# A change to a kernel

A Trainium2 kernel in raw Bass. Each change is traced through the code before it is run; then its result is given, and at the end why.

## The inputs

From the reference program:

~~~python
D_MODEL = 1024
BATCH = 1
SEQ = 1024
DEPTH = 2
HEAD_DIM = 64
A_HEADS = D_MODEL // 4 // HEAD_DIM
A_WIDTH = A_HEADS * HEAD_DIM
B_HEADS = D_MODEL // 2 // (2 * HEAD_DIM)
B_QK = B_HEADS * 2 * HEAD_DIM
B_V = B_HEADS * 2 * HEAD_DIM
C_WIDTH = D_MODEL // 4
MIX_WIDTH = A_WIDTH + B_V + C_WIDTH
IN_COLS = 3 * A_WIDTH + 2 * B_QK + B_V + 3 * C_WIDTH
SPLITS = (A_WIDTH, 2 * A_WIDTH, 3 * A_WIDTH,
          3 * A_WIDTH + B_QK, 3 * A_WIDTH + 2 * B_QK, 3 * A_WIDTH + 2 * B_QK + B_V,
          3 * A_WIDTH + 2 * B_QK + B_V + C_WIDTH, 3 * A_WIDTH + 2 * B_QK + B_V + 2 * C_WIDTH)
DILATED_PATTERNS = ((128, 1), (512, 4), (2048, 16))
Q_BLOCK = 128
CONV_WIDTH = 3
D_FF = ((8 * D_MODEL // 3 + 127) // 128) * 128
ROPE_THETA = 500000.0
ROPE_FRACTION = 4
NORM_EPS = 1e-6
SUBLN_EPS = 1e-5
kernel_name = "hybrid_dilated_diffattn_shortconv_block"
_drawn_inputs = setup_inputs
def setup_inputs(seed: int = 0) -> dict:
    key = jax.random.key(seed)
    ks = jax.random.split(key, 16)
    def nrm(k, shape, scale):
        return jax.random.normal(k, shape, jnp.float32) * scale
    return {
        "x": nrm(ks[0], (BATCH, SEQ, D_MODEL), 1.0),
        "positions": jnp.tile(jnp.arange(SEQ, dtype=jnp.int32)[None, :], (BATCH, 1)),
        "norm_mix_g": 1.0 + nrm(ks[1], (DEPTH, D_MODEL), 0.05),
        "w_in": nrm(ks[2], (DEPTH, D_MODEL, IN_COLS), D_MODEL ** -0.5),
        "lambda_q1": nrm(ks[3], (DEPTH, HEAD_DIM), 0.1),
        "lambda_k1": nrm(ks[4], (DEPTH, HEAD_DIM), 0.1),
        "lambda_q2": nrm(ks[5], (DEPTH, HEAD_DIM), 0.1),
        "lambda_k2": nrm(ks[6], (DEPTH, HEAD_DIM), 0.1),
        "subln_g": 1.0 + nrm(ks[7], (DEPTH, 2 * HEAD_DIM), 0.05),
        "conv_mix_w": nrm(ks[8], (DEPTH, CONV_WIDTH, C_WIDTH), CONV_WIDTH ** -0.5),
        "w_out": nrm(ks[9], (DEPTH, MIX_WIDTH, D_MODEL), MIX_WIDTH ** -0.5),
        "norm_ffn_g": 1.0 + nrm(ks[10], (DEPTH, D_MODEL), 0.05),
        "w_up": nrm(ks[11], (DEPTH, D_MODEL, 2 * D_FF), D_MODEL ** -0.5),
        "conv_ffn_w": nrm(ks[12], (DEPTH, CONV_WIDTH, D_FF), CONV_WIDTH ** -0.5),
        "w_down": nrm(ks[13], (DEPTH, D_FF, D_MODEL), D_FF ** -0.5),
        "final_g": 1.0 + nrm(ks[14], (D_MODEL,), 0.05),
    }
def setup_inputs(seed=0):
    import zlib
    import numpy as np
    out = dict(_drawn_inputs(seed))
    spreads = {}
    factors = {}
    for name, (base, spread) in spreads.items():
        noise = np.random.default_rng([zlib.crc32(name.encode()), seed]).standard_normal(out[name].shape)
        drawn = base * np.exp(spread * noise) if base else spread * noise
        out[name] = __import__('jax').numpy.asarray(drawn.astype(out[name].dtype))
    for name, factor in factors.items():
        out[name] = (out[name] * factor).astype(out[name].dtype)
    return out
~~~

## The kernel

This version passes the check below. Parts that the changes do not touch are left out, as marked.

~~~python
import math
from contextlib import ExitStack
import numpy as np
import concourse.bass as bass
import concourse.mybir as mybir
P = 128
D_MODEL = 1024
SEQ = 1024
DEPTH = 2
HEAD_DIM = 64
A_UNITS = D_MODEL // 4 // P
B_UNITS = D_MODEL // 2 // P
# ... lines 13 to 15 left out
KT = D_MODEL // P
QB = SEQ // P
HALF = 512
# ... lines 19 to 32 left out
W_SLOTS = 2
PAIRS = F_TILES // 2
ADDS = (PAIRS - 1) * KT + 2 * KT
# ... lines 36 to 46 stand in the diff
W_BLOCKS = 2 * W_SLOTS
ROUNDED_BY_POOL = PRODUCTS + W_BLOCKS
F_SLOTS = 4
# ... lines 50 to 53 left out
V_SUBLN_SCALED = V_NEG_LAM + 1
LAY = V_SUBLN_SCALED + 1
V_FFN_G, V_NEXT_G = LAY, LAY + KT
# ... lines 57 to 79 left out
FINAL = ATTENDING - 1
EARLY, OPENED = (0, 1, 2), (3, 4)
LATE = (5, 6, 7)
LATE_ORDER = ((5, 0), (6, 0), (7, 0), (7, 1), (6, 1), (5, 1))
NARROW = "narrow"
OUT_TILES = EARLY + OPENED + (NARROW,) + LATE + (LATE[0],)
OUT_ORDER = OPENED + EARLY + LATE
# ... lines 87 to 89 left out
ATTENTION_TILES = len(PROJECTIONS) + len(OUT_TILES)
# ... lines 91 to 108 left out
def weight_plan():
    plan = []
    for layer in range(DEPTH):
# ... lines 112 to 128 left out
def weight_blocks():
    blocks, products, downs = [], 0, 0
# ... lines 131 to 140 left out
class Seen:
    def __init__(self):
        self.count = {}
    def __call__(self, semaphore, n=1):
        self.count[semaphore] = self.count.get(semaphore, 0) + n
        return self.count[semaphore]
def build(nc, x_t, positions, stream, vectors, first_g, rope, identity, causal, dilation, out_t):
# ... lines 148 to 151 left out
    plan, used_by_halves, blocks_used = weight_plan(), halves_used(), weight_blocks()
    blocks_of_layer = len(blocks_used)
    ctx = ExitStack()
    with ctx:
        def sbuf(name, shape, dtype=f32):
            return ctx.enter_context(nc.sbuf_tensor(name, shape, dtype))
        def sem(name):
            return ctx.enter_context(nc.semaphore(name))
# ... lines 160 to 166 left out
        q_next, k_next = sbuf("q_next", [P, SEQ]), sbuf("k_next", [P, SEQ])
        q_split, k_twice = shared(("q_split", [P, 2, SEQ], f32r), ("k_twice", [P, 2, SEQ], f32r))
        x_first, = shared(("x_first", [P, 2, KT // 2, HALF], f32))
# ... lines 170 to 175 left out
        _, x_second = shared(("below_second", [P, 6, KT // 2, 2, HALF], f32), ("x_second", [P, 2, KT // 2, HALF], f32))
# ... lines 177 to 179 left out
        x_blocks = {}
        for name in ("B22", "T3", "T2", "T4", "B11", "B21", "T1"):
            x_blocks[name] = (sbuf(name + "_hi", [P, KT // 2, HALF], f32r), sbuf(name + "_lo", [P, KT // 2, HALF], f32r))
        more_stage = sbuf("more_stage", [P, F_SLOTS - W_SLOTS, D_MODEL])
        eye, ones = sbuf("eye", [P, P]), sbuf("ones", [P, P])
# ... lines 185 to 189 left out
        total, share = total_share[:, 0, :, :], total_share[:, 1, :, :]
        head_sums = sbuf("head_sums", [P, 2, QB])
        factor = sbuf("factor", [P, 2])
# ... lines 193 to 200 stand in the diff
        shuffled, gated_x, gated_b = h[:, 5, :], h[:, 4, :], h[:, 5, :]
        turn_by = heads[:, 5, 0:2]
        lam, lam_exp = heads[:, 6, 0:2 * DEPTH], heads[:, 7, 0:2 * DEPTH]
        place, angle, turns = (heads[:, n, :] for n in range(2, 5))
        sine, cosine = heads[:, 0, :], heads[:, 1, :]
        squares = ((q_next[:, :], k_next[:, :], v_next[:, :], v_cur[:, :, :].rearrange("p b d -> p (b d)"),
                    padded[:, PAD:], prob[:, 0, 1, :], prob[:, 1, 0, :], prob[:, 1, 1, :]),
                   (q_next[:, :], k_next[:, :], heads[:, :, :].rearrange("p b d -> p (b d)"), rstd_all[:, :],
                    x_squares[:, :], more_x_squares[:, :], padded[:, PAD:]))
        final_heads = v_next[:, :].rearrange("p (b d) -> p b d", d=P)
        diagonal = squares[0][0]
        turned_groups = (padded[:, PAD:PAD + HALF], padded[:, PAD + HALF:])
        low, high = slice(0, HEAD_DIM), slice(HEAD_DIM, P)
        halves_of_t = (slice(0, HALF), slice(HALF, SEQ))
        def bank(b, n=1):
            return ps[:, b:b + n, :].rearrange("p b t -> p (b t)")
        PROJ, SCORE, TURNED, HEAD = 0, 2, 6, 7
        DOWN = SCORE + 2
        SPARE = SCORE + 2
# ... lines 220 to 225 stand in the diff
        def groups(i, dilated):
            return [(j, b, min(4, i + 1 - b)) for j in ((1, 0) if dilated else (0,)) for b in range(0, i + 1, 4)]
        def half_added(layer, m, t):
# ... lines 229 to 233 left out
        def gain_of(layer, column, m):
            return vec[:, layer, column + m:column + m + 1]
        stage_full = [sem(f"stage_full{s}") for s in range(F_SLOTS)]
        stage_free = sem("stage_free")
# ... lines 238 to 249 left out
        half_done, evac_done = sem("half_done"), sem("evac_done")
        down_done, add_done = sem("down_done"), sem("add_done")
        block_raw, block_hi, block_ready = sem("block_raw"), sem("block_hi"), sem("block_ready")
# ... lines 253 to 258 stand in the diff
        zeros_ready = sem("zeros_ready")
        diag_ready, spread_done, rstd_ready = sem("diag_ready"), sem("spread_done"), sem("rstd_ready")
        next_ready, hi_kept, cur_ready = sem("next_ready"), sem("hi_kept"), sem("cur_ready")
# ... lines 262 to 280 left out
        def made(layer, x, k):
            return layer * len(MADE) + MADE.index((x, k)) + 1
        def rounded(layer, x, k):
            return layer * len(ROUNDED) + ROUNDED.index((x, k)) + 1
        def rested(layer, x, k):
            return layer * len(RESTED) + RESTED.index((x, k)) + 1
        def raw(x, k):
            return x_raw[x][:, k, :] if x in x_raw else bank(CHAIN[k])
# ... lines 289 to 318 left out
        def _(sp):
            last_in = {}
            def load(n):
                layer, kind, which, s = plan[n]
                base, place = layer * LAYER_TILES, stages[s]
                if s in last_in:
                    sp.wait_ge(stage_free, last_in[s] + 1)
# ... lines 326 to 334 left out
                else:
                    columns = slice(which * P, (which + 1) * P)
                    rows = place.rearrange("p (u n) -> p u n", n=P)
# ... lines 338 to 347 left out
            def load_h(layer):
                for n, m in enumerate(MIX_ORDER + (FINAL,)):
# ... lines 350 to 356 left out
                    rows = slice(m * P, (m + 1) * P)
                    sp.dma_start(h[:, m, :], (saved_h if layer else x_t)[rows, :]).then_inc(h_back[m], 16)
            def load_x(t, m):
                rows = x_t[m * P:(m + 2) * P, halves_of_t[t]].rearrange("(k p) t -> p k t", p=P)
                sp.dma_start(h[:, m:m + 2, halves_of_t[t]], rows).then_inc(x_in[t][m // 2], 16)
            def load_tables(layer):
# ... lines 363 to 365 left out
                sp.wait_ge(stage_free, layer * len(plan) // DEPTH)
# ... lines 367 to 403 left out
        def _(pool):
            seen = Seen()
            tile, block_at = [0], [0]
            def split():
                layer, kind, _, s = plan[tile[0]]
                n = tile[0] - layer * (len(plan) // DEPTH)
                tile[0] += 1
                wide = slice(0, P * len(EARLY) if kind == NARROW else D_MODEL)
                pool.wait_ge(stage_full[s], seen(stage_full[s], 32 if kind == "out" else 16))
                if n >= W_SLOTS:
                    ahead = n - W_SLOTS if n < ATTENTION_TILES - 1 else n - 1
                    pool.wait_ge(half_done, layer * LAYER_HALVES + used_by_halves[ahead])
                elif layer:
# ... lines 417 to 419 left out
                pool.tensor_tensor(w_lo[:, s, wide], stage[:, s, wide], w_hi[:, s, wide].bitcast(f32), ALU.subtract)\
                    .then_inc(pool_seq, 1)
# ... lines 422 to 430 stand in the diff
                pool.tensor_tensor(out, a, b, op).then_inc(pool_seq, 1)
                pool.wait_ge(pool_seq, seen(pool_seq))
            def round_block(raw):
# ... lines 434 to 438 left out
                pool.tensor_copy(block_of(w_hi, block_at[0]), raw).then_inc(pool_seq, 1)
                pool.wait_ge(pool_seq, seen(pool_seq))
            def rest_of_block(raw):
# ... lines 442 to 445 left out
                pool.tensor_tensor(block_of(w_lo, n), raw, block_of(w_hi, n).bitcast(f32), ALU.subtract)\
                    .then_inc(pool_seq, 1)
                pool.wait_ge(pool_seq, seen(pool_seq))
                pool.sem_inc(block_ready, 1)
# ... lines 450 to 485 stand in the diff
                if rounded:
                    whole_block(a11)
                    whole_block(a22)
                else:
                    pool.sem_inc(block_raw, 2)
                    rest_of_block(a11)
                    rest_of_block(a22)
                combine(s1, a21, a22, ALU.add)
                if not rounded:
                    pool.sem_inc(block_raw, 1)
                combine(s3, a11, a21, ALU.subtract)
                combine(s2, s1, a11, ALU.subtract)
                if rounded:
                    whole_block(s1)
                    whole_block(s2)
                    pool.sem_inc(block_raw, 2)
                else:
                    pool.sem_inc(block_raw, 3)
# ... lines 504 to 508 left out
                pool.sem_inc(block_raw, 1)
                rest_of_block(s4)
                pool.sem_inc(stage_free, 2)
            def down_weights():
                tiles = staged(), staged()
                pool.sem_inc(block_raw, 4)
# ... lines 515 to 517 left out
                pool.sem_inc(stage_free, 2)
            def add_squares(rows, parts, m, other):
                combine(rows[m][:, parts], rows[m][:, parts], rows[other][:, parts], ALU.add)
            def sum_ffn(layer):
                rows = squares[1]
# ... lines 523 to 529 left out
                pool.sem_inc(pairs_ready, 1)
            def sum_last(t):
# ... lines 532 to 536 left out
                pool.sem_inc(pairs_ready, 1)
            def split_mix(layer, m):
# ... lines 539 to 545 left out
                pool.tensor_tensor(lo, h[:, m, :], hi.bitcast(f32), ALU.subtract).then_inc(mix_by_pool, 1)
# ... lines 547 to 552 left out
            for layer in range(DEPTH):
# ... lines 554 to 560 left out
                pool.wait_ge(half_done, layer * LAYER_HALVES + PROJECTED)
                for m in SPLIT_BY_POOL[1:]:
                    split_mix(layer, m)
# ... lines 564 to 569 stand in the diff
                        down_weights()
# ... lines 571 to 577 stand in the diff
        def _(pe):
            seen = Seen()
            tile, half, turned, block_at = [0], [0], [0], [0]
# ... lines 581 to 614 left out
            def out_rows(n, t, b, units, start, stop, between={}):
                s = slot_of(n)
                for u in units:
                    if u in between:
                        between[u]()
                    hi, lo = mixed[u]
                    ended = three_pass(bank(b), s, slice(u * P, (u + 1) * P), hi[:, halves_of_t[t]],
                                       lo[:, halves_of_t[t]], start and u == units[0], stop and u == units[-1])
                return ended
            def block_pass(out, n, w, hi, lo, start, stop):
                columns = slice(w * P, (w + 1) * P)
# ... lines 626 to 636 stand in the diff
                            pe.wait_ge(t1_lo_ready, fresh * KT // 2 + k + 1)
                        else:
                            pe.wait_ge(b_lo_ready, rested(fresh, x, k))
                    ended = block_pass(bank(b), n, k, hi[:, k, :], lo[:, k, :], k == 0, k == KT // 2 - 1)
# ... lines 641 to 664 stand in the diff
                    if x == "T3":
                        pe.wait_ge(first_kept, layer * F_TILES + f + 1)
                    elif x in earlier:
                        pe.wait_ge(combined, before + earlier[x])
                    product(x, b)
            def down(layer, pair):
                blocks = [next_block() for _ in range(4)]
                for m in range(KT):
                    if m % (KT // 2) == 0:
                        here = blocks[m // (KT // 2) * 2:][:2]
# ... lines 675 to 677 left out
                    if pair == 0 and m < 2:
                        pe.wait_ge(combined, PRODUCTS * (layer * F_TILES + 1))
# ... lines 680 to 687 left out
            def last_down(layer):
                blocks = [next_block() for _ in range(4)]
# ... lines 690 to 692 left out
                pe.wait_ge(block_ready, blocks[3] + 1)
                pe.wait_ge(mix_ready, (layer + 1) * F_TILES - 1)
                pe.wait_ge(add_done, half_added(layer, 0, 0) - 1)
                for f in range(2):
                    if f:
                        pe.wait_ge(mix_ready, (layer + 1) * F_TILES)
                    for m, b in enumerate(ROW_BANKS):
                        if f == 0 and b in ADDED_UP:
                            pe.wait_ge(combined, PRODUCTS * ((layer + 1) * F_TILES - 1) + ADDED_UP[b])
# ... lines 702 to 704 left out
                last = layer == DEPTH - 1
# ... lines 706 to 728 left out
            def sum_last_rows(layer):
                pe.wait_ge(partial_ready, seen(partial_ready))
                pe.wait_ge(squares_ready[1], KT * (2 * layer + 2))
                rows = [squares[1][p] for p in (0, OUT_ORDER.index(LATE_ORDER[4][0]), OUT_ORDER.index(LATE_ORDER[5][0]))]
                for b in range(QB // 2):
                    for row in rows:
                        ended = pe.matmul(ps[:, NORM[1], b:b + 1], row[:, HALF + b * P:HALF + (b + 1) * P], ones[:, 0:1],
                                          start=row is rows[0], stop=row is rows[-1])
                ended.then_inc(sum_done, 1)
            def spread(t):
                pe.wait_ge(diag_ready, seen(diag_ready))
                pe.matmul(bank(NORM[t]), ones[:, :], diagonal[:, halves_of_t[t]], start=True, stop=True)\
                  .then_inc(spread_done, 1)
# ... lines 742 to 797 left out
            def turn_group(g, i, dilated, layer, u, n):
                j, b0, blocks = groups(i, dilated)[n]
# ... lines 800 to 810 left out
            def attend_group(g, i, dilated, layer, u, n):
                j, b0, blocks = groups(i, dilated)[n]
# ... lines 813 to 909 left out
            def out_projection(layer):
# ... lines 911 to 935 left out
                between = {(7, 1): {4: lambda: sum_squares(0)}, (6, 1): {2: lambda: spread(0)}}
# ... lines 937 to 946 left out
            pe.matmul(ps[:, HEAD, 0:2 * DEPTH], ones[:, :], lam[:, :], start=True, stop=True).then_inc(lam_summed, 1)
# ... lines 948 to 964 left out
        def _(act):
# ... lines 966 to 972 left out
            def keep_rstd(norm, t):
                act.wait_ge(spread_done, 2 * norm + t + 1)
                act.activation(rstd_all[:, halves_of_t[t]], bank(NORM[t]), ACT.Copy).then_inc(rstd_ready, 1)
# ... lines 976 to 982 left out
            def keep_first_product(layer, f):
                if f:
                    act.wait_ge(value_ready, layer * F_TILES + f)
                act.wait_ge(product_done, PRODUCTS * (layer * F_TILES + f) + 1)
                out = q_next[:, 0:HALF] if f else padded[:, PAD:PAD + HALF]
                act.activation(out, bank(STEADY[0][2]), ACT.Copy).then_inc(first_kept, 1)
            def prepare_ffn(layer):
# ... lines 990 to 994 left out
                def square_late(n):
                    m, t = LATE_ORDER[n]
# ... lines 997 to 1018 stand in the diff
                        act.wait_ge(add_done, half_added(layer, m, t))
                        if layer < DEPTH - 1:
                            head_tile(m, t, gain_of(layer, V_NEXT_G, m))
# ... lines 1022 to 1026 left out
            def keep_turned(g, i, dilated, n):
                size = groups(i, dilated)[n][2] * P
                act.wait_ge(turned_done, turned[0] + 1)
                act.activation(turned_groups[turned[0] % 2][:, 0:size], ps[:, TURNED, 0:size], ACT.Copy)\
                   .then_inc(turned_out, 1)
                turned[0] += 1
            def keep_v():
                act.wait_ge(v_turned, seen(v_turned))
                flat = v_cur[:, :, :].rearrange("p b d -> p (b d)")
                for t in range(2):
                    act.activation(flat[:, halves_of_t[t]], bank(IDLE[t]), ACT.Copy).then_inc(v_kept, 1)
            def keep_mix(layer, u):
                act.wait_ge(heads_turned, seen(heads_turned))
                by = 1.0 if u < A_UNITS else gain_of(layer, V_SUBLN_SCALED, 0)
# ... lines 1041 to 1050 left out
            def keep_first(layer):
                part = halves_of_t[0]
                act.wait_ge(first_rotated, 2 * layer + 1)
                act.activation(q_split[low, 0, part], q_next[low, part], ACT.Copy).then_inc(first_hi_kept, 1)
                act.activation(q_split[high, 1, part], q_next[high, part], ACT.Copy).then_inc(first_hi_kept, 1)
                act.wait_ge(first_rotated, 2 * layer + 2)
                act.activation(k_twice[high, 0, part], k_next[low, part], ACT.Copy).then_inc(first_hi_kept, 1)
                act.activation(k_twice[low, 1, part], k_next[high, part], ACT.Copy).then_inc(first_hi_kept, 1)
            def keep_q(attended, part=slice(0, SEQ)):
# ... lines 1060 to 1062 left out
                act.activation(q_split[low, 0, part], q_next[low, part], ACT.Copy).then_inc(hi_kept, 1)
                act.activation(q_split[high, 1, part], q_next[high, part], ACT.Copy).then_inc(hi_kept, 1)
            def cross_k(attended, part=slice(0, SEQ)):
                act.wait_ge(next_ready, 2 * attended + 2)
                act.activation(k_twice[high, 0, part], k_next[low, part], ACT.Copy).then_inc(hi_kept, 1)
                act.activation(k_twice[low, 1, part], k_next[high, part], ACT.Copy).then_inc(hi_kept, 1)
# ... lines 1069 to 1074 left out
            def keep_head(g, i, u):
# ... lines 1076 to 1078 left out
                if dilated:
                    for j in range(2):
                        act.activation(heads[:, i, HEAD_DIM * j:HEAD_DIM * (j + 1)],
                                       ps[:, HEAD, HEAD_DIM * j:HEAD_DIM * (j + 1)], ACT.Copy,
                                       scale=share[:, g % 2, j:j + 1]).then_inc(head_out, 1)
                else:
                    act.activation(heads[:, i, :], ps[:, HEAD, 0:P], ACT.Copy, scale=share[:, g % 2, 0:1])\
                       .then_inc(head_out, 1)
                    act.activation(ps[:, HEAD, P:2 * P], ps[:, HEAD, 0:P], ACT.Square,
                                   scale=share[:, g % 2, 0:1], accum_out=head_sums[:, u // FINAL, i:i + 1]).then_inc(head_out, 1)
            def split_second_channel(layer):
                act.wait_ge(half_done, layer * LAYER_HALVES + PROJECTED)
                act.wait_ge(conv_done, (layer + 1) * C_UNITS)
                act.activation(x_hi[:, C1, :], h[:, C1, :], ACT.Copy).then_inc(mix_hi_done, 1)
# ... lines 1093 to 1122 left out
            def conv_center(out, tap):
                act.wait_ge(gate_ready, seen(gate_ready))
                act.activation(out, padded[:, PAD:], ACT.Copy, scale=tap).then_inc(gate_used, 1)
            def round_blocks(count):
                for _ in range(count):
# ... lines 1128 to 1132 left out
                    act.activation(block_of(w_hi, at), raw_block(layer, n), ACT.Copy).then_inc(block_hi, 1)
# ... lines 1134 to 1184 left out
            for layer in range(DEPTH):
# ... lines 1186 to 1189 left out
                ahead = None
                for what, n in feed_forward():
# ... lines 1192 to 1198 left out
                    ahead = what
                prepare_next(layer)
        @block.vector
        def _(dve):
            seen = Seen()
            half, adds, sums = [0], [0], [0]
# ... lines 1205 to 1249 left out
            def partial(norm, t, first):
                part, rows = halves_of_t[t], squares[norm % 2]
                if first > 1:
                    dve.wait_ge(pairs_ready, {1: 1, 3: 2, 4: 3 + t}[norm])
                for m in range(first, KT):
                    dve.wait_ge(squares_ready[t], KT * norm + m + 1)
                    other = rows[m][:, part] if m < len(rows) else bank(LAST_SQUARES[t])
# ... lines 1257 to 1261 left out
            def roots(t):
# ... lines 1263 to 1266 left out
                blocks = [P, QB // 2, P]
# ... lines 1268 to 1304 left out
            def tops(layer, u, i):
                g, keys, dilated = step_of(layer, u, i), (i + 1) * P, u < A_UNITS
                mask = dilated_mask if dilated else causal_mask
                if g >= 2:
                    before = (layer, u, i - 1) if i else (layer, u - 1, QB - 1) if u else (layer - 1, FINAL, QB - 1)
# ... lines 1310 to 1348 left out
            def convolve(layer, channel):
# ... lines 1350 to 1352 left out
                for back in (1, 2):
                    dve.scalar_tensor_tensor(out[:, back:], gated_x[:, 0:SEQ - back], gain_of(layer, taps, 2 - back),
                                             out[:, back:], ALU.mult, ALU.add).then_inc(dve_seq, 1)
                    dve.wait_ge(dve_seq, seen(dve_seq))
            def gate_out(channel):
                dve.wait_ge(evac_done, half[0])
                dve.tensor_tensor(h[:, channel, :], gated_b, h[:, channel, :], ALU.mult).then_inc(conv_done, 1)
# ... lines 1360 to 1363 left out
            def rest_of_turned(layer, u, rounded, rested):
                dve.wait_ge(rounded, 2 * (layer + 1))
                for t in range(2):
                    dve.scalar_tensor_tensor(x_lo[:, u, halves_of_t[t]], bank(IDLE[t]),
                                             gain_of(layer, V_SUBLN_SCALED, 0),
                                             x_hi[:, u, halves_of_t[t]].bitcast(f32), ALU.mult, ALU.subtract)\
                       .then_inc(rested, 1)
# ... lines 1371 to 1470 left out
                        add_out(layer, m, t, banks[(2 * n + t) % 4])
                for n, (m, t) in enumerate(LATE_ORDER[:3]):
                    add_out(layer, m, t, PROJ + n % 2)
# ... lines 1474 to 1486 stand in the diff
                    dve.tensor_tensor(lo[:, k, :], raw(x, k), hi[:, k, :].bitcast(f32), ALU.subtract)\
                       .then_inc(b_lo_ready, 1)
                def add_late(n):
                    add_out(layer, *LATE_ORDER[n], PROJ + n % 2)
                partial(norm, 0, SUMMED_FFN)
                roots(0)
                add_late(3)
                dve.wait_ge(squares_ready[1], KT * norm + SUMMED_FFN + 1)
                dve.tensor_tensor(squares[1][0][:, HALF:], bank(LAST_SQUARES[1]), squares[1][0][:, HALF:], ALU.add)\
                   .then_inc(partial_ready, 1)
                dve.wait_ge(spread_done, 2 * norm + 1)
                for k in rows:
                    take("B11", k)
# ... lines 1500 to 1524 stand in the diff
                    for k in rows[1:]:
                        form(x, k, ahead, {"T3": "B12", "T2": "B11"}[x], {"T3": ALU.subtract, "T2": ALU.add}[x])
                        rest(x, k - 1)
                    form(after, 0, x, other, op)
# ... lines 1529 to 1545 stand in the diff
            def add_product(layer, f, n, other, b, out, kept=None, taken=False):
                if kept is not None:
                    dve.wait_ge(kept, layer * F_TILES + f + 1)
                else:
                    dve.wait_ge(combined, sums[0])
                dve.wait_ge(product_done, PRODUCTS * (layer * F_TILES + f) + n)
                if taken:
                    dve.scalar_tensor_tensor(out, bank(b), -1.0, other, ALU.mult, ALU.add).then_inc(combined, 1)
                else:
                    dve.tensor_tensor(out, bank(b), other, ALU.add).then_inc(combined, 1)
                sums[0] += 1
            def combine(layer, f):
                gates, ups = padded[:, PAD:], q_next[:, :]
                low_gates, high_gates, low_ups, high_ups = gates[:, 0:HALF], gates[:, HALF:], ups[:, 0:HALF], ups[:, HALF:]
                u2, u3 = low_gates, high_gates
                add_product(layer, f, 4, low_ups, 3, u2, first_kept)
                add_product(layer, f, 4, u2, 2, high_ups)
                add_product(layer, f, 5, u2, 0, u3)
                add_product(layer, f, 5, u3, 1, low_gates, taken=True)
                add_product(layer, f, 5, u3, 2, high_gates)
                dve.wait_ge(combined, sums[0])
                dve.sem_inc(gate_ready, 1)
                add_product(layer, f, 6, low_ups, 3, low_ups, first_kept)
                convolve_gates(layer, f)
                add_product(layer, f, 7, high_ups, 2, high_ups)
                dve.sem_inc(conv_ready, 1)
                value()
            def convolve_gates(layer, f):
                if f == 0:
                    dve.wait_ge(combined, sums[0])
                    dve.sem_inc(gate_ready, 1)
                dve.wait_ge(gate_used, seen(gate_used))
                for back in (1, 2):
                    tap = gain_of(layer, V_CONV_FFN + TAPS * f, TAPS - 1 - back)
                    dve.scalar_tensor_tensor(k_next[:, :], padded[:, PAD - back:PAD - back + SEQ], tap,
                                             k_next[:, :], ALU.mult, ALU.add).then_inc(dve_seq, 1)
                    dve.wait_ge(dve_seq, seen(dve_seq))
            def value():
                dve.wait_ge(silu_done, seen(silu_done))
                dve.wait_ge(combined, sums[0])
                dve.tensor_tensor(k_next[:, :], k_next[:, :], q_next[:, :], ALU.mult).then_inc(dve_seq, 1)
                dve.wait_ge(dve_seq, seen(dve_seq))
                dve.sem_inc(value_ready, 1)
            def value_rest(f):
                dve.wait_ge(hi_ready, seen(hi_ready))
                dve.tensor_tensor(mix_lo[f % 2], k_next[:, :], mix_hi[f % 2].bitcast(f32), ALU.subtract).then_inc(mix_ready, 1)
            def feed(layer):
                ahead = None
                for what, n in feed_forward():
# ... lines 1595 to 1607 left out
                    ahead = what
# ... lines 1609 to 1618 left out
            def last_norm():
                def out(t, rows):
                    for m in rows:
                        dve.scalar_tensor_tensor(h[:, m, halves_of_t[t]], h[:, m, halves_of_t[t]],
                                                 gain_of(DEPTH - 1, V_NEXT_G, m), bank(NORM[t]),
                                                 ALU.mult, ALU.mult).then_inc(out_ready, 1)
# ... lines 1625 to 1644 left out
            def angles():
# ... lines 1646 to 1648 left out
                dve.tensor_scalar(angle, angle, turn_by[:, 0:1], None, ALU.mult).then_inc(dve_seq, 1)
                dve.wait_ge(dve_seq, seen(dve_seq))
                dve.tensor_scalar(turns, angle, 1 / TWO_PI, None, ALU.mult).then_inc(dve_seq, 1)
                dve.wait_ge(dve_seq, seen(dve_seq))
                dve.tensor_scalar(turns, turns, ROUNDER, None, ALU.add).then_inc(dve_seq, 1)
                dve.wait_ge(dve_seq, seen(dve_seq))
                dve.tensor_scalar(turns, turns, -ROUNDER, None, ALU.add).then_inc(dve_seq, 1)
                dve.wait_ge(dve_seq, seen(dve_seq))
                for part in (TURN_A, TURN_B, TURN_C):
                    dve.scalar_tensor_tensor(angle, turns, -part, angle, ALU.mult, ALU.add).then_inc(dve_seq, 1)
# ... lines 1659 to 1661 left out
                dve.tensor_scalar(turns, angle, -1.0, None, ALU.mult).then_inc(dve_seq, 1)
# ... lines 1663 to 1729 left out
    for layer in range(DEPTH):
# ... lines 1731 to 1757 left out
    for layer in range(DEPTH):
# ... lines 1759 to 1791 left out
~~~

## The check

Each version is built for the chip and then run in the instruction-level simulator with its race detector on. The run must end, and the outputs must be finite and agree with the reference within bounds. A version can fail by a data race, a semaphore race, a deadlock, NaN or inf, wrong values, a read of memory that it has not written, or a refusal by the build. The simulator fills memory that was never written with NaN and refuses most reads of bytes that still belong to an earlier tile.

## Change 1, to the kernel above

~~~diff
--- before.py
+++ after.py
@@ -36,11 +36,13 @@
 SUMMED_FFN, SUMMED = 5, 6
 STEADY = (("A11", "B11", 0), ("A22", "T4", 1), ("S1", "T1", 2), ("S2", "T2", 3), ("S3", "T3", 0), ("A12", "B21", 3),
           ("S4", "B22", 2))
-FIRST = (("A11", "B11", 0), ("A12", "B21", 1), ("S4", "B22", 2), ("S3", "T3", 3), ("S2", "T2", 0), ("A22", "T4", 1),
-         ("S1", "T1", 2))
+FIRST = (("A11", "B11", 0), ("A12", "B21", 1), ("S4", "B22", 2), ("S3", "T3", 3), ("S2", "T2", 0), ("S1", "T1", 1),
+         ("A22", "T4", 2))
 PRODUCTS = len(STEADY)
-MADE = [(x, k) for x in ("B11", "B21", "B22", "B12", "T3", "T2", "T4") for k in range(D_MODEL // 2 // P)]
-ROUNDED = [(x, k) for x in ("B11", "B21", "B22", "T3", "T2", "T1", "T4") for k in range(D_MODEL // 2 // P)]
+MADE = [(x, k) for x in ("B11", "B21", "B22", "T3", "T2", "T4") for k in range(D_MODEL // 2 // P)]
+ROUNDED = [(x, k) for x in ("B11", "B21", "B22", "T3") for k in range(D_MODEL // 2 // P)]
+ROUNDED += [(x, k) for k in range(D_MODEL // 2 // P) for x in ("T2", "T1")]
+ROUNDED += [("T4", k) for k in range(D_MODEL // 2 // P)]
 RESTED = [(x, k) for x in ("B11", "B21", "B22", "T3", "T2", "T4") for k in range(D_MODEL // 2 // P)]
 LAYER_PRODUCTS = PRODUCTS * F_TILES
 HALF_TILE = D_MODEL // 2
@@ -193,8 +195,9 @@
         rs = sbuf("rs", [P, 3, QB])
         ps = ctx.enter_context(nc.psum_tensor("ps", [P, 8, HALF], f32))
         mix_hi, mix_lo = ([mix[:, f, n, :] for f in range(2)] for n in range(2))
-        x_raw = {"B11": x_first[:, 0, :, :], "B21": x_first[:, 1, :, :],
-                 "B12": x_second[:, 0, :, :], "T1": x_second[:, 1, :, :]}
+        x_raw = {"B11": x_first[:, 0, :, :], "B12": x_second[:, 0, :, :], "T1": x_second[:, 1, :, :]}
+        kept_b21, second_rstd = x_first[:, 1, :, :], k_next[:, 0:HALF]
+        early_sums = [x_second[:, 0, n, :] for n in range(3)]
         mixed = [(x_hi[:, u, :], x_lo[:, u, :]) for u in range(MIX_UNITS)]
         mixed[0] = (mix_for_tables[:, 0, :], mix_for_tables[:, 1, :])
         stages = [stage[:, n, :] for n in range(W_SLOTS)] + [more_stage[:, n, :] for n in range(F_SLOTS - W_SLOTS)]
@@ -220,6 +223,7 @@
         IDLE = (SCORE + 1, SCORE + 3)
         ROW_BANKS, RING = (4, 5, 6, 7, 0, 1, 3, 2), (4, 5, 0, 1)
         NORM, THIRD, LAST_SQUARES = (SCORE, SCORE + 1), (TURNED, HEAD), (TURNED, HEAD)
+        SPREAD_AGAIN = SCORE
         CHAIN = (4, 5, 6, 7)
         ADDED_UP = {0: 3, 1: 4, 3: 6, 2: 7}
         OPEN_BANKS = {OPENED[0]: (PROJ, PROJ + 1), OPENED[1]: (SCORE, SCORE + 2)}
@@ -253,6 +257,8 @@
         product_done, first_kept, combined = sem("product_done"), sem("first_kept"), sem("combined")
         xn_ready, b_hi_ready, b_lo_ready = sem("xn_ready"), sem("b_hi_ready"), sem("b_lo_ready")
         t1_made, t1_lo_ready = sem("t1_made"), sem("t1_lo_ready")
+        b21_kept, b12_scaled, b12_made = sem("b21_kept"), sem("b12_scaled"), sem("b12_made")
+        spread_again, second_kept = sem("spread_again"), sem("second_kept")
         tables_saved, tables_back = sem("tables_saved"), sem("tables_back")
         squares_ready, pairs_ready = [sem(f"squares_ready{t}") for t in range(2)], sem("pairs_ready")
         partial_ready, sum_done = sem("partial_ready"), sem("sum_done")
@@ -422,9 +428,10 @@
                 pool.wait_ge(pool_seq, seen(pool_seq))
                 pool.sem_inc(w_ready, 1)
                 pool.sem_inc(stage_free, 1)
-            def staged():
-                s = plan[tile[0]][3]
-                tile[0] += 1
+            def staged(ahead=None):
+                s = plan[tile[0] + (ahead or 0)][3]
+                if ahead is None:
+                    tile[0] += 1
                 pool.wait_ge(stage_full[s], seen(stage_full[s], 16))
                 return stages[s][:, 0:HALF_TILE], stages[s][:, HALF_TILE:]
             def combine(out, a, b, op):
@@ -450,36 +457,44 @@
             def whole_block(raw):
                 round_block(raw)
                 rest_of_block(raw)
-            def first_weights(layer):
-                (a11, a12), (a21, a22) = staged(), staged()
-                whole_block(a11)
-                whole_block(a12)
-                s3 = a11
+            def first_sums():
+                (a11, a12), (a21, a22) = staged(1), staged(2)
+                s3, s4, s2 = early_sums
                 combine(s3, a11, a21, ALU.subtract)
-                s4 = a12
                 combine(s4, a12, a22, ALU.subtract)
                 combine(s4, s4, s3, ALU.add)
-                whole_block(s4)
-                whole_block(s3)
-                s2 = a11
-                combine(s2, a22, s3, ALU.subtract)
-                whole_block(s2)
-                whole_block(a22)
+                s1 = a21
+                combine(s1, a21, a22, ALU.add)
+                combine(s2, s1, a11, ALU.subtract)
+                return (a11, a12, s4, s3, s2), (s1, a22)
+            def first_weights(layer, ahead, last):
+                tile[0] += 2
+                for raw in ahead[:2]:
+                    whole_block(raw)
+                pool.sem_inc(stage_free, 1)
+                for raw in ahead[2:]:
+                    whole_block(raw)
+                s1, a22 = last
+                whole_block(s1)
+                pool.wait_ge(second_kept, layer + 1)
                 for k in range(KT // 2):
-                    pool.wait_ge(xn_ready, made(layer, "B12", k))
+                    pool.wait_ge(b12_scaled, layer * KT // 2 + k + 1)
+                    pool.tensor_tensor(x_raw["B12"][:, k, :], x_raw["T1"][:, k, :], second_rstd, ALU.mult)\
+                        .then_inc(b12_made, 1)
+                pool.wait_ge(b12_made, (layer + 1) * KT // 2)
+                for k in range(KT // 2):
+                    pool.wait_ge(xn_ready, made(layer, "B11", k))
                     pool.tensor_tensor(x_raw["T1"][:, k, :], x_raw["B12"][:, k, :], x_raw["B11"][:, k, :], ALU.subtract)\
                         .then_inc(t1_made, 1)
                     pool.wait_ge(t1_made, layer * KT // 2 + k + 1)
-                s1 = a21
-                combine(s1, a21, a22, ALU.add)
-                whole_block(s1)
                 hi, lo = x_blocks["T1"]
                 for k in range(KT // 2):
                     pool.wait_ge(b_hi_ready, rounded(layer, "T1", k))
                     pool.tensor_tensor(lo[:, k, :], x_raw["T1"][:, k, :], hi[:, k, :].bitcast(f32), ALU.subtract)\
                         .then_inc(t1_lo_ready, 1)
                     pool.wait_ge(t1_lo_ready, layer * KT // 2 + k + 1)
-                pool.sem_inc(stage_free, 2)
+                whole_block(a22)
+                pool.sem_inc(stage_free, 1)
             def weights(rounded):
                 (a11, a12), (a21, a22) = staged(), staged()
                 s1, s2, s3, s4 = a22, a11, a21, a12
@@ -564,6 +579,7 @@
                 for _ in range(len(OUT_TILES) - 3):
                     split()
                 sum_ffn(layer)
+                sums = first_sums()
                 split()
                 for what, n in feed_forward():
                     if what == "down":
@@ -571,7 +587,7 @@
                     elif n:
                         weights(n == 1)
                     else:
-                        first_weights(layer)
+                        first_weights(layer, *sums)
             for t in range(2):
                 sum_last(t)
         @block.tensor
@@ -626,11 +642,13 @@
                 pe.matmul(out, block_of(w_hi, n)[:, columns], hi, start=start, stop=False)
                 pe.matmul(out, block_of(w_hi, n)[:, columns], lo, start=False, stop=False)
                 return pe.matmul(out, block_of(w_lo, n)[:, columns], hi, start=False, stop=stop)
-            def product(x, b, fresh=None):
+            def product(x, b, fresh=None, between={}):
                 n = next_block()
                 pe.wait_ge(block_ready, n + 1)
                 hi, lo = x_blocks[x]
                 for k in range(KT // 2):
+                    if k in between:
+                        between[k]()
                     if fresh is not None:
                         pe.wait_ge(b_hi_ready, rounded(fresh, x, k))
                         if x == "T1":
@@ -641,24 +659,27 @@
                 ended.then_inc(product_done, 1)
             def first_products(layer):
                 before = layer * PRODUCTS * F_TILES
+                between = {"B11": {2: lambda: sum_last_rows(layer)}, "B21": {3: lambda: spread_second(layer)}}
                 for _, x, b in FIRST:
-                    if x == "B21":
-                        spread(1)
                     if x in ("B11", "B21"):
                         take_bank(b)
+                    elif x == "B22":
+                        pe.wait_ge(second_kept, layer + 1)
                     elif x == "T2":
                         pe.wait_ge(first_kept, layer * F_TILES + 1)
+                    elif x == "T1":
+                        pe.wait_ge(combined, before + 1)
                     elif x == "T4":
-                        pe.wait_ge(combined, before + 1)
-                    elif x == "T1":
                         pe.wait_ge(combined, before + 3)
-                    product(x, b, layer)
-                    if x == "B11":
-                        sum_last_rows(layer)
+                    product(x, b, layer, between.get(x, {}))
+            def spread_second(layer):
+                spread(1)
+                pe.matmul(bank(SPREAD_AGAIN), ones[:, :], diagonal[:, HALF:], start=True, stop=True)\
+                  .then_inc(spread_again, 1)
             def products(layer, f):
                 before = PRODUCTS * (layer * F_TILES + f)
                 if f == 1:
-                    earlier = {"B11": 2 - PRODUCTS, "T4": 5 - PRODUCTS, "T1": 0, "T2": 4 - PRODUCTS, "B21": 1, "B22": 5}
+                    earlier = {"B11": 2 - PRODUCTS, "T4": 6 - PRODUCTS, "T1": 0, "T2": 4 - PRODUCTS, "B21": 1, "B22": 5}
                 else:
                     earlier = {"B11": 3 - PRODUCTS, "T4": 4 - PRODUCTS, "T1": 0, "T2": 6 - PRODUCTS, "B21": 1, "B22": 5}
                 for _, x, b in STEADY:
@@ -997,22 +1018,35 @@
                     act.wait_ge(evac_done, done + 2 * (KT - len(LATE)) + n + 1)
                     p = OUT_ORDER.index(m)
                     square_tile(squares[1][p][:, halves_of_t[t]] if p < KT - 1 else bank(LAST_SQUARES[t]), m, t)
-                def round_rows(x):
-                    for k in range(KT // 2):
-                        if x == "T1":
-                            act.wait_ge(t1_made, layer * KT // 2 + k + 1)
-                        else:
-                            act.wait_ge(xn_ready, made(layer, x, k))
-                        act.activation(x_blocks[x][0][:, k, :], raw(x, k), ACT.Copy).then_inc(b_hi_ready, 1)
+                def round_row(x, k):
+                    if x == "T1":
+                        act.wait_ge(t1_made, layer * KT // 2 + k + 1)
+                    else:
+                        act.wait_ge(xn_ready, made(layer, x, k))
+                    act.activation(x_blocks[x][0][:, k, :], raw(x, k), ACT.Copy).then_inc(b_hi_ready, 1)
+                def round_rows(*blocks):
+                    for x, k in ROUNDED:
+                        if x in blocks:
+                            round_row(x, k)
                 for n in range(4):
                     square_late(n)
                 round_rows("B11")
                 square_late(4)
+                round_rows("B21")
                 square_late(5)
-                round_rows("B21")
+                for k in range(KT // 2):
+                    act.activation(x_raw["T1"][:, k, :], h[:, k, HALF:], ACT.Copy, scale=gain_of(layer, V_FFN_G, k))\
+                       .then_inc(b12_scaled, 1)
+                for k in range(KT // 2):
+                    act.wait_ge(b_lo_ready, rested(layer, "B21", k))
+                    act.activation(kept_b21[:, k, :], raw("B21", k), ACT.Copy).then_inc(b21_kept, 1)
+                act.wait_ge(spread_again, layer + 1)
+                act.activation(second_rstd, bank(SPREAD_AGAIN), ACT.Copy).then_inc(second_kept, 1)
                 keep_first_product(layer, 0)
-                for x in ("B22", "T3", "T2", "T1", "T4"):
-                    round_rows(x)
+                round_rows("B22")
+                round_rows("T3")
+                round_rows("T2", "T1")
+                round_rows("T4")
             def prepare_next(layer):
                 for t in range(2):
                     for m in range(KT):
@@ -1474,13 +1508,19 @@
             def first_blocks(layer):
                 norm, rows = 2 * layer + 1, range(KT // 2)
                 def take(x, k):
-                    m, t = {"B11": (k, 0), "B21": (KT // 2 + k, 0), "B12": (k, 1), "B22": (KT // 2 + k, 1)}[x]
+                    m, t = {"B11": (k, 0), "B21": (KT // 2 + k, 0), "B22": (KT // 2 + k, 1)}[x]
+                    if x == "B22":
+                        dve.wait_ge(b21_kept, layer * KT // 2 + k + 1)
                     dve.scalar_tensor_tensor(raw(x, k), h[:, m, halves_of_t[t]], gain_of(layer, V_FFN_G, m),
                                              bank(NORM[t]), ALU.mult, ALU.mult).then_inc(xn_ready, 1)
                 def form(x, k, ahead, other, op):
                     dve.wait_ge(b_lo_ready, rested(layer, ahead, k))
-                    dve.wait_ge(xn_ready, made(layer, other, k))
-                    dve.tensor_tensor(raw(x, k), raw(ahead, k), raw(other, k), op).then_inc(xn_ready, 1)
+                    if other == "B12":
+                        dve.wait_ge(b12_made, layer * KT // 2 + k + 1)
+                    else:
+                        dve.wait_ge(xn_ready, made(layer, other, k))
+                    by = kept_b21[:, k, :] if other == "B21" else raw(other, k)
+                    dve.tensor_tensor(raw(x, k), raw(ahead, k), by, op).then_inc(xn_ready, 1)
                 def rest(x, k):
                     dve.wait_ge(b_hi_ready, rounded(layer, x, k))
                     hi, lo = x_blocks[x]
@@ -1500,25 +1540,22 @@
                 for k in rows:
                     rest("B11", k)
                 add_late(4)
-                add_late(5)
                 for k in rows:
                     take("B21", k)
+                rest("B21", 0)
+                rest("B21", 1)
+                add_late(5)
+                rest("B21", 2)
+                rest("B21", 3)
                 roots(1)
-                for k in rows:
-                    rest("B21", k)
+                dve.wait_ge(b_lo_ready, rested(layer, "B21", rows[-1]))
                 dve.wait_ge(spread_done, 2 * norm + 2)
                 take("B22", 0)
-                take("B22", 1)
-                rest("B22", 0)
-                take("B22", 2)
-                rest("B22", 1)
-                take("B22", 3)
-                rest("B22", 2)
-                take("B12", 0)
-                rest("B22", 3)
+                for k in rows[1:]:
+                    take("B22", k)
+                    rest("B22", k - 1)
                 add_product(layer, 0, 2, padded[:, PAD:PAD + HALF], 1, q_next[:, 0:HALF], first_kept)
-                for k in rows[1:]:
-                    take("B12", k)
+                rest("B22", rows[-1])
                 form("T3", 0, "B22", "B12", ALU.subtract)
                 for x, ahead, after, other, op in (("T3", "B22", "T2", "B11", ALU.add),
                                                    ("T2", "T3", "T4", "B21", ALU.subtract)):
@@ -1529,17 +1566,19 @@
                     rest(x, rows[-1])
                 gates = padded[:, PAD:]
                 low_gates, high_gates, high_ups = gates[:, 0:HALF], gates[:, HALF:], q_next[:, HALF:]
-                u2, u3 = low_gates, high_gates
-                add_product(layer, 0, 5, u2, 0, u2)
-                for k in rows[1:]:
+                u2, u3 = low_gates, low_gates
+                for k in (1, 2):
                     form("T4", k, "T2", "B21", ALU.subtract)
                     rest("T4", k - 1)
-                rest("T4", rows[-1])
+                add_product(layer, 0, 5, u2, 0, u2)
                 add_product(layer, 0, 5, u2, 2, high_ups)
+                form("T4", 3, "T2", "B21", ALU.subtract)
+                rest("T4", 2)
+                rest("T4", 3)
                 add_product(layer, 0, 5, u2, 3, u3)
-                add_product(layer, 0, 6, u3, 1, low_gates, taken=True)
-                add_product(layer, 0, 7, high_ups, 2, high_ups)
-                add_product(layer, 0, 7, u3, 2, high_gates)
+                add_product(layer, 0, 6, high_ups, 1, high_ups)
+                add_product(layer, 0, 6, u3, 1, high_gates)
+                add_product(layer, 0, 7, u3, 2, low_gates, taken=True)
                 convolve_gates(layer, 0)
                 dve.sem_inc(conv_ready, 1)
                 value()
~~~

### Trace

1. The hunks in order.
- Constants: `FIRST` puts S1·T1 in bank 1 and A22·T4 in bank 2. `MADE` drops B12. `ROUNDED` interleaves T2 and T1.
- Buffers: raw B21 moves from `x_first[:, 1]` to banks 4 to 7. `kept_b21` takes `x_first[:, 1]`, `second_rstd` takes `k_next[:, 0:HALF]`, and `early_sums` takes three rows of `x_second[:, 0]`.
- `SPREAD_AGAIN` is bank 2, and there are five new semaphores.
- Pool: `staged(ahead)`, `first_sums`, and a new `first_weights` that makes B12.
- PE: `between`, `spread_second`, and new waits.
- ACT: scaled h goes into raw T1, B21 is copied to SBUF, `second_rstd` is kept, and the rounding order changes.
- DVE: takes, rests and f = 0 additions are reordered.

2. Weight algebra. `s3 = a11-a21`, `s4 = a12-a22+s3`, `s1 = a21+a22` in a21's place after s3 has read a21, and `s2 = s1-a11`. The removed code had s2 = a22-s3, which is the same sum. Blocks go out as a11, a12, s4, s3, s2, s1, a22, matching `FIRST`. Each `combine` waits on `pool_seq`, so the in-place s1 is safe.

3. Stage cursor. `staged(1)` and `staged(2)` run before the last `split()`, with `tile[0]` at that last tile. They name the next two tiles, `split()` adds 1 and `tile[0] += 2` adds the rest. The two `stage_free` increments still total two. The first follows the last read of a11 and a12: s4, s3 and s2 already sit in `early_sums`. The second follows `whole_block(a22)`. Whether the peeked tiles use slots other than the last out tile's depends on the left-out `weight_plan`.

4. Are the early sums overwritten too soon? S2's `whole_block` ends with a `pool_seq` wait, and Pool writes B12 only after that. The overlay under `x_second` is left out. Its neighbours in the attention phase cannot be checked, and this stays open.

5. Semaphore counts. DVE raises `xn_ready` for B11, B21, B22, T3, T2, T4, as `MADE` lists. Rests run B11, B21, B22, T3, T2, T4 with k rising, as `RESTED` lists; T4 rests are 0, 1, 2, 3. ACT walks `ROUNDED` itself: B11, B21, B22, T3, then (T2,0), (T1,0), (T2,1) and so on, then T4. All three counts agree.

6. B21 in banks 4 to 7. Banks 6 and 7 are `LAST_SQUARES`. DVE reads bank 6 in `partial(norm, 0, ...)` and bank 7 in the `partial_ready` addition, both before `take("B21", k)`. ACT reads bank 4+k for rounding after `made`. DVE's `rest` waits for `rounded`, ACT's second read waits for `rested(layer, "B21", k)`, and `take("B22", k)` waits for `b21_kept` at k+1. No bank is shared by two engines at once, which the Trainium skill requires of PSUM. `form("T4", k)` reads `kept_b21` after DVE has seen every `b21_kept`.

7. Second spread. PE's `spread(1)` waits for `diag_ready`, raised by `roots(1)` after all B11 and B21 takes, the last readers of bank 2. The new matmul then overwrites bank 2. ACT waits for `spread_again` and raises `second_kept`. Product B22, also in bank 2, waits for `second_kept`. Bank 3 is rewritten by product T3 only after T3 is rounded, hence after every B22 take.

8. Interleaving inside open groups. `sum_last_rows` writes bank 3 while B11 is open in bank 0. `spread_second` writes banks 3 and 2 while B21 is open in bank 1. The Trainium skill says a first matmul clears written-bits only in its own bank and quadrants, so both open groups keep theirs.

9. Does B11 at k = 2 deadlock? It waits for `squares_ready[1]`, which needs `square_late(5)`. ACT reaches that after rounding B21. DVE reaches `add_late(5)` after taking all of B21 and resting rows 0 and 1, which need only those roundings. `add_late(4)` precedes the B21 takes and needs nothing from the first products. The chain ends. `roots(1)` follows rests 2 and 3 and needs `sum_done`, raised inside B11. B21 at k = 3 then gets `diag_ready`.

10. Does Pool deadlock? With four block slots, S2 reuses A11's slot after product 1 and S1 reuses A12's after product 2. Neither needs B12. Then `second_kept` and `b12_scaled` arrive from ACT, which waited only for B21's rests and the spread. B12 is made, DVE's `form("T3", 0)` passes, and T1 is made. ACT's (T1,0) sits before (T2,1) but needs only `t1_made`, which waits for nothing from T2. A22 in S4's slot needs product 3, whose last B22 rest follows an addition needing only product 2.

11. `second_rstd`. Low `k_next` held the t = 0 square row. Its readers finish before `roots(0)`, and ACT's write follows `roots(1)` through `spread_again`. The high-half operands of `sum_last_rows` are rows 0, 6 and 5, not this place. The next overwrite, ACT's convolution centre, comes after all f = 0 products, so after Pool's reads through T1. Pool's operands are all SBUF, as GpSimd requires.

12. Raw T1. ACT writes h·gain there. Pool multiplies row k into B12 row k, waits for all of `b12_made`, then writes B12-B11 over it. If T1's hi block overlays B12 raw, ACT's (T1,k) follows `made(T2,k)`, which follows all T3 forms, the last DVE reads of B12. The h rows 0 to 3 at t = 1 were added before the late tiles, and ACT has waited for `evac_done` beyond them.

13. Addition algebra for f = 0. The first addition gives low ups = P1 + A12·B21 (bank 1). Second, u2 = P1 + S2·T2 (bank 0). Third, high ups = u2 + S4·B22 (bank 2). Fourth, u3 = u2 + S3·T3 (bank 3). Fifth and sixth add S1·T1 (bank 1) to high ups and to u3 for high gates. Seventh, low gates = u3 - A22·T4 (bank 2). These equal the steady formulas, and each addition waits for `combined`, so in-place u3 holds.

14. Bank reuse. T1 into bank 1 waits for addition 1, T4 into bank 2 for addition 3, and T2 into bank 0 for `first_kept`. At f = 1, B11 (bank 0) waits for addition 2, T4 (bank 1) for 6, T1 (bank 2) for all 7, and T2 (bank 3) for 4. All match step 13. For product 5, DVE first forms T4 rows 1 and 2, which needs T2 rests and ACT's T1 roundings, all reachable by step 10.

15. Weighing. No printed line leads to a failure. The riskiest new access is the early Pool write of `early_sums`, whose later reuse closes with the `pool_seq` waits, while its overlay stays unseen. The riskiest printed one is B22 over B21 in PSUM, closed by `dve.wait_ge(b21_kept, ...)`. A pass is forecast; the residual risk is a race in the hidden overlay.

Verdict before the run: it passes the check (chance of passing: 73 in 100).

### Result

The version passed the check. It also gave the right result on a Trainium2 chip.

## Why change 1 passed

A near version failed with a data race:

~~~text
PsumBankConflict: PSUM bank conflict (core 0): Activation READ(ps) and the earlier DVE READ(ps) both use PSUM bank 6, partitions 0-31, and nothing orders them: the earlier instruction is DVE instruction #683 and engine Activation is only synchronized with DVE instructions through #682.
Prior Instruction I-21371 : DVE TensorTensor wait:S[b_hi_ready]>=7 out=[dt.float32r@B21_lo_set+1024:[[2048, 128], [1, 512]]] in=[dt.float32@ps_set+3072:[[4096, 128], [1, 512]], dt.float32@B21_hi_set+1024:[[2048, 128], [1, 512]]] op=AluOpType.subtract  update:S[b_lo_ready]++1
[cut]
~~~

From that version to this one:

~~~diff
--- before.py
+++ after.py
@@ -1036,8 +1036,9 @@
                 square_late(5)
                 for k in range(KT // 2):
-                    act.activation(kept_b21[:, k, :], raw("B21", k), ACT.Copy).then_inc(b21_kept, 1)
-                for k in range(KT // 2):
                     act.activation(x_raw["T1"][:, k, :], h[:, k, HALF:], ACT.Copy, scale=gain_of(layer, V_FFN_G, k))\
                        .then_inc(b12_scaled, 1)
+                for k in range(KT // 2):
+                    act.wait_ge(b_lo_ready, rested(layer, "B21", k))
+                    act.activation(kept_b21[:, k, :], raw("B21", k), ACT.Copy).then_inc(b21_kept, 1)
                 act.wait_ge(spread_again, layer + 1)
                 act.activation(second_rstd, bank(SPREAD_AGAIN), ACT.Copy).then_inc(second_kept, 1)
@@ -1509,4 +1510,6 @@
                 def take(x, k):
                     m, t = {"B11": (k, 0), "B21": (KT // 2 + k, 0), "B22": (KT // 2 + k, 1)}[x]
+                    if x == "B22":
+                        dve.wait_ge(b21_kept, layer * KT // 2 + k + 1)
                     dve.scalar_tensor_tensor(raw(x, k), h[:, m, halves_of_t[t]], gain_of(layer, V_FFN_G, m),
                                              bank(NORM[t]), ALU.mult, ALU.mult).then_inc(xn_ready, 1)
@@ -1546,5 +1549,4 @@
                 rest("B21", 3)
                 roots(1)
-                dve.wait_ge(b21_kept, (layer + 1) * KT // 2)
                 dve.wait_ge(b_lo_ready, rested(layer, "B21", rows[-1]))
                 dve.wait_ge(spread_done, 2 * norm + 2)
~~~

The tightest place is raw B21 in PSUM banks 4 to 7. DVE's `rest("B21", k)` reads bank 4+k, and ACT's copy into `kept_b21` reads the same bank.

In the near version that copy followed `square_late(5)` with no wait on the rests. The message names the DVE TensorTensor waiting for `b_hi_ready` >= 7. That is `rest("B21", 2)`: index 4 + 2, plus 1. It reads ps at 3072 = 6 × 512, bank 6. Activation was synchronised only through #682, likely `add_late(5)`, which stands just before that rest and is what `square_late(5)` waits for.

The line that now orders the pair is `act.wait_ge(b_lo_ready, rested(layer, "B21", k))`. Reader against reader counts: the PSUM page of the Trainium skill measured ScalarE-read with VectorE-read on one bank and quadrant as a collision, so message and skill agree.

The other side is `dve.wait_ge(b21_kept, layer * KT // 2 + k + 1)` in `take`, which holds B22's write until row k is copied. It replaces the near version's single wait for all rows. Moving the `b12_scaled` loop first does not order this pair.

The trace in hindsight. Step 6 decided it: it quotes both waits around banks 4 to 7. Step 15 ranks that access first among printed ones but names only `b21_kept`; the near version failed on the other wait.

Step 13 is false in "each addition waits for `combined`": six of the seven do, and the first passes `first_kept` and waits on that instead.

Step 10 is false in "an addition needing only product 2": that addition also waits for `first_kept`, hence product 1 and ACT's copy. The chain still ends.

Step 12 supposes that T1's hi block may overlay raw B12. The printed `x_blocks` loop gives T1 an `sbuf` pair; whether it lies on the bytes of `x_second` depends on left-out lines.

Steps 3 and 4 rested on left-out lines (`weight_plan`, the overlay under `x_second`). The pass settles these doubts in the simulator; the chip run gave the right result.

To carry over. When a value moves from SBUF into a PSUM bank, list every engine that reads that bank and check that a semaphore orders each pair, two reads included, as well as the next write.
